# A change to a kernel

A Trainium2 kernel in Tile for eight cores. Each change is traced through the code before it is run; then its result is given, and at the end why.

## The inputs

From the reference program:

~~~python
D_MODEL = 1024
BATCH = 1
SEQ = 4096
DEPTH = 1
CHUNK = 64
Q_BLOCK = 128
FOX_HEADS = 8
FOX_HEAD_DIM = 64
FOX_WIDTH = FOX_HEADS * FOX_HEAD_DIM
RET_HEADS = 4
RET_HEAD_DIM = 128
RET_WIDTH = RET_HEADS * RET_HEAD_DIM
D_MIX = FOX_WIDTH + RET_WIDTH
SPLIT_SIZES = [FOX_WIDTH, FOX_WIDTH, FOX_WIDTH, FOX_WIDTH, FOX_HEADS, RET_WIDTH, RET_WIDTH, RET_WIDTH, RET_WIDTH]
D_IN = sum(SPLIT_SIZES)
ROPE_BASE = 10000.0
NORM_EPS = 1e-6
GN_EPS = 1e-5
kernel_name = "hybrid_fox_retention_block"
_drawn_inputs = setup_float32
def setup_float32(seed: int = 0) -> dict:
    key = jax.random.key(0)
    kx, kg1, kin, kfb, kout, kg2 = jax.random.split(key, 6)
    x = jax.random.normal(kx, (BATCH, SEQ, D_MODEL), jnp.float32)
    pre_norm_gain = 1.0 + 0.02 * jax.random.normal(kg1, (DEPTH, D_MODEL), jnp.float32)
    w_in = jax.random.normal(kin, (DEPTH, D_MODEL, D_IN), jnp.float32) * (D_MODEL ** -0.5)
    fox_forget_bias = jnp.linspace(1.0, 6.0, FOX_HEADS, dtype=jnp.float32)[None, :] + 0.01 * jax.random.normal(kfb, (DEPTH, FOX_HEADS), jnp.float32)
    w_out = jax.random.normal(kout, (DEPTH, D_MIX, D_MODEL), jnp.float32) * (D_MIX ** -0.5)
    post_norm_gain = 1.0 + 0.02 * jax.random.normal(kg2, (DEPTH, D_MODEL), jnp.float32)
    return {"x": x, "pre_norm_gain": pre_norm_gain, "w_in": w_in, "fox_forget_bias": fox_forget_bias, "w_out": w_out, "post_norm_gain": post_norm_gain}
def setup_float32(seed=0):
    import zlib
    import numpy as np
    out = dict(_drawn_inputs(seed))
    spreads = {}
    factors = {}
    for name, (base, spread) in spreads.items():
        noise = np.random.default_rng([zlib.crc32(name.encode()), seed]).standard_normal(out[name].shape)
        drawn = base * np.exp(spread * noise) if base else spread * noise
        out[name] = __import__('jax').numpy.asarray(drawn.astype(out[name].dtype))
    for name, factor in factors.items():
        out[name] = (out[name] * factor).astype(out[name].dtype)
    return out
def setup_inputs():
    return {k: jnp.asarray(v).astype(jnp.bfloat16) for k, v in setup_float32(0).items()}
~~~

## The kernel

This version passes the check below.

~~~python
import numpy as np
import ml_dtypes
import concourse.bass as bass
import concourse.tile as tile
from concourse import mybir
from concourse.kernels.custom_comms.mesh import (
    tile_mesh_allgather_device,
    tile_mesh_alltoall_device,
)
BF = mybir.dt.bfloat16
F32 = mybir.dt.float32
ACT = mybir.ActivationFunctionType
ALU = mybir.AluOpType
AX = mybir.AxisListType
GROUPS = [list(range(8))]
NP_BF = ml_dtypes.bfloat16
AXES = ("core_a", "core_b", "hbm")
VW = 70
def input_shard_spec():
    return {"x": (None, AXES, None)}
def _tables():
    lg = np.log1p(-np.exp(np.linspace(np.log(1.0 / 32), np.log(1.0 / 512), 4)))
    inv = 1.0 / (10000.0 ** (np.arange(64) / 64.0))
    ang = np.arange(4096)[:, None] * inv[None, :]
    cos, sin = np.cos(ang), np.sin(ang)
    rope = np.stack([cos, -sin, sin], 1).reshape(8, 4, 128, 3, 64).transpose(0, 2, 1, 3, 4)
    rope = np.ascontiguousarray(rope.reshape(8, 128, 768)).astype(NP_BF)
    i = np.arange(128)
    sc = 128.0 ** -0.5
    dec = np.zeros((128, 4, 4, 128))
    for h in range(4):
        for d in range(4):
            m = np.exp(lg[h] * np.abs(128 * d + i[None, :] - i[:, None]))
            if d == 0:
                m = m * ((i[:, None] // 64) <= (i[None, :] // 64))
            dec[:, h, d, :] = m * sc
    dec = dec.reshape(128, 2048).astype(NP_BF)
    loc = np.arange(512)
    qdec = np.exp(lg[:, None] * (loc[None, :] + 1.0))
    qdec = np.broadcast_to(qdec.reshape(1, 2048), (128, 2048)).astype(NP_BF)
    kdec = np.exp(lg[None, None, :] * (511.0 - (np.arange(4)[None, :, None] * 128 + i[:, None, None]))) * sc
    kdec = kdec.reshape(128, 16).astype(np.float32)
    wst = np.zeros((8, 8, 4))
    for r in range(8):
        for s in range(r):
            wst[r, s] = np.exp(lg * 512.0 * (r - 1 - s))
    wst = np.broadcast_to(wst.reshape(8, 1, 32), (8, 128, 32)).astype(np.float32)
    tri = (i[:, None] <= i[None, :]).astype(NP_BF)
    ident = np.eye(128).astype(NP_BF)
    neg = np.where(i[:, None] > i[None, :], -1e30, 0.0).astype(NP_BF)
    ones = np.ones((128, 128)).astype(NP_BF)
    blk = np.zeros((128, 2))
    blk[:64, 0] = 1
    blk[64:, 1] = 1
    cst = np.concatenate([tri, ident, neg, ones, blk.astype(NP_BF)], axis=1)
    return rope, dec, np.ascontiguousarray(qdec), kdec, np.ascontiguousarray(wst), cst
def kernel(tc, ins, outs):
    nc = tc.nc
    out = outs[0]
    rope_np, dec_np, qdec_np, kdec_np, wst_np, cst_np = _tables()
    rope_d = nc.inline_tensor(rope_np, name="ropetab")
    dec_d = nc.inline_tensor(dec_np, name="dectab")
    qdec_d = nc.inline_tensor(qdec_np, name="qdectab")
    kdec_d = nc.inline_tensor(kdec_np, name="kdectab")
    wst_d = nc.inline_tensor(wst_np, name="wsttab")
    cst_d = nc.inline_tensor(cst_np, name="csttab")
    x = ins["x"][0]
    w_in = ins["w_in"][0].rearrange("(k p) c -> p k c", p=128)
    w_out = ins["w_out"][0].rearrange("(k p) c -> p k c", p=128)
    pid = nc.sync.partition_id()
    from contextlib import ExitStack
    with ExitStack() as es:
        cp = es.enter_context(tc.sbuf_pool(name="const", bufs=1))
        wk = es.enter_context(tc.sbuf_pool(name="work", bufs=2))
        pp = es.enter_context(tc.sbuf_pool(name="pt", bufs=3))
        ps_s = es.enter_context(tc.psum_pool(name="ps_s", bufs=2))
        ps_a = es.enter_context(tc.psum_pool(name="ps_a", bufs=1))
        ps_g = es.enter_context(tc.psum_pool(name="ps_g", bufs=2))
        def T(name, shape, dt=BF, tag="", bufs=None):
            return cp.tile(shape, dt, name=name, tag=tag or name, bufs=bufs)
        xin = T("xin", [128, 4, 1024])
        for t in range(4):
            (nc.sync if t % 2 == 0 else nc.scalar).dma_start(out=xin[:, t, :], in_=x[t * 128:(t + 1) * 128, :])
        g1b = T("g1b", [128, 1024])
        nc.gpsimd.dma_start(out=g1b[:], in_=ins["pre_norm_gain"][0:1, :].partition_broadcast(128) if False else ins["pre_norm_gain"][0:1, :].broadcast_to([128, 1024]))
        cst = T("cst", [128, 514])
        nc.gpsimd.dma_start(out=cst[:], in_=cst_d[:, :])
        tri, ident, neg, ones, blk = cst[:, 0:128], cst[:, 128:256], cst[:, 256:384], cst[:, 384:512], cst[:, 512:514]
        def wload(name, c0, n, eng):
            t = T(name, [128, 8, n], tag="w" if n == 512 else "", bufs=4 if n == 512 else None)
            eng.dma_start(out=t[:], in_=w_in[:, :, c0:c0 + n])
            return t
        wfk = wload("wfk", 512, 512, nc.sync)
        wfq = wload("wfq", 0, 512, nc.sync)
        wfv = wload("wfv", 1024, 512, nc.sync)
        wff = wload("wff", 2048, 8, nc.gpsimd)
        fbb = T("fbb", [128, 8])
        nc.gpsimd.dma_start(out=fbb[:], in_=ins["fox_forget_bias"][0:1, :].broadcast_to([128, 8]))
        wrk = wload("wrk", 2568, 512, nc.sync)
        wrv = wload("wrv", 3080, 512, nc.sync)
        wrq = wload("wrq", 2056, 512, nc.sync)
        wfz = wload("wfz", 1536, 512, nc.sync)
        wrz = wload("wrz", 3592, 512, nc.sync)
        rope = T("rope", [128, 4, 3, 64])
        nc.sync.dma_start(out=rope[:], in_=rope_d[bass.ds(pid, 1)].rearrange("o p (t c d) -> p (o t) c d", t=4, c=3))
        wst = T("wst", [128, 8, 4], F32)
        nc.sync.dma_start(out=wst[:], in_=wst_d[bass.ds(pid, 1)].rearrange("o p (r h) -> p (o r) h", r=8))
        dec = T("dec", [128, 4, 512])
        nc.sync.dma_start(out=dec[:], in_=dec_d[:, :].rearrange("p (h c) -> p h c", h=4))
        qdec = T("qdec", [128, 4, 512])
        nc.sync.dma_start(out=qdec[:], in_=qdec_d[:, :].rearrange("p (h c) -> p h c", h=4))
        kdec = T("kdec", [128, 4, 4], F32)
        nc.sync.dma_start(out=kdec[:], in_=kdec_d[:, :].rearrange("p (t h) -> p t h", t=4))
        wo = T("wo", [128, 8, 1024])
        nc.sync.dma_start(out=wo[:], in_=w_out)
        g2b = T("g2b", [128, 1024])
        nc.sync.dma_start(out=g2b[:], in_=ins["post_norm_gain"][0:1, :].broadcast_to([128, 1024]))
        mhalf = T("mhalf", [128, 16], F32)
        nc.vector.memset(mhalf[:], -0.5)
        def rsqrt(o, i, n):
            nc.gpsimd.tensor_tensor(out=o, in0=i, in1=mhalf[:, 0:n], op=ALU.pow)
        xT = T("xT", [128, 8, 512])
        for t in range(4):
            sq = wk.tile([128, 1024], BF, name="sq", bufs=1)
            ssq = wk.tile([128, 1], F32, name="ssq")
            nc.scalar.activation(sq[:], xin[:, t, :], ACT.Square, accum_out=ssq[:])
            ms = wk.tile([128, 1], F32, name="ms")
            nc.vector.tensor_scalar(ms[:], ssq[:], 1.0 / 1024, 1e-6, op0=ALU.mult, op1=ALU.add)
            rstd = wk.tile([128, 1], F32, name="rstd")
            rsqrt(rstd[:], ms[:], 1)
            xs = wk.tile([128, 1024], BF, name="xs")
            nc.vector.scalar_tensor_tensor(out=xs[:], in0=xin[:, t, :], scalar=rstd[:], in1=g1b[:], op0=ALU.mult, op1=ALU.mult)
            pt = ps_g.tile([128, 8, 128], BF, name="g")
            for k in range(8):
                nc.tensor.transpose(pt[:, k, :], xs[:, k * 128:(k + 1) * 128], ident)
            if t % 2 == 0:
                nc.scalar.copy(out=xT[:, :, t * 128:(t + 1) * 128], in_=pt[:])
            else:
                nc.vector.tensor_copy(out=xT[:, :, t * 128:(t + 1) * 128], in_=pt[:])
        qk_send = T("qk_send", [64, 2, 8, 512], tag="big")
        QT = T("QT", [66, 8, 512])
        KT = T("KT", [66, 8, 512])
        nc.vector.memset(KT[64:66, :, :], 1.0)
        qs_prod = T("prod", [128, 3, 4, 512], tag="p12")
        for which, w in ((1, wfk), (0, wfq)):
            for m in range(4):
                p = ps_g.tile([128, 512], F32, name="g")
                for k in range(8):
                    nc.tensor.matmul(p[:], lhsT=w[:, k, m * 128:(m + 1) * 128], rhs=xT[:, k, :], start=(k == 0), stop=(k == 7))
                sc = 1.0 if which else 0.125
                nc.scalar.activation(qk_send[:, which, 2 * m, :], p[0:64, :], ACT.Copy, scale=sc)
                nc.vector.tensor_scalar(qk_send[:, which, 2 * m + 1, :], p[64:128, :], sc, None, op0=ALU.mult)
            tile_mesh_alltoall_device(tc, (KT if which else QT)[0:64], qk_send[:, which], replica_groups=GROUPS)
        for m in range(4):
            for e in range(2):
                h = 2 * m + e
                for kind, (a, b) in enumerate(((0, 1), (0, 0), (1, 1))):
                    nc.vector.tensor_tensor(out=qs_prod[64 * e:64 * e + 64, kind, m, :], in0=qk_send[:, a, h, :], in1=qk_send[:, b, h, :], op=ALU.mult)
        v_send = T("v_send", [128, 8, 4, VW], tag="vsz")
        nc.vector.memset(v_send[:, :, :, 64:65], 1.0)
        pf = ps_a.tile([128, 4, 8], F32, name="acc0")
        nc.vector.memset(pf[:], 0.0)
        for t in range(4):
            for k in range(8):
                nc.tensor.matmul(pf[:, t, :], lhsT=xT[:, k, t * 128:(t + 1) * 128], rhs=wff[:, k, :], start=False, stop=(k == 7), skip_group_check=True)
        for t in range(4):
            p = ps_g.tile([128, 512], F32, name="g")
            for k in range(8):
                nc.tensor.matmul(p[:], lhsT=xT[:, k, t * 128:(t + 1) * 128], rhs=wfv[:, k, :], start=(k == 0), stop=(k == 7))
            nc.scalar.copy(out=v_send[:, :, t, 0:64], in_=p[:].rearrange("p (h d) -> p h d", h=8))
        fl = T("fl", [128, 4, 8], F32)
        nc.vector.tensor_tensor(out=fl[:], in0=pf[:], in1=fbb[:].unsqueeze(1).broadcast_to([128, 4, 8]), op=ALU.add)
        fa = T("fa", [128, 32], F32)
        flf = fl[:].rearrange("p t h -> p (t h)")
        nc.scalar.activation(fa[:], flf, ACT.Abs)
        fe = T("fe", [128, 32], F32)
        nc.scalar.activation(fe[:], fa[:], ACT.Exp, scale=-1.0)
        fln = T("fln", [128, 32], F32)
        nc.scalar.activation(fln[:], fe[:], ACT.Ln, bias=1.0)
        logf = T("logf", [128, 4, 8], F32)
        nc.vector.scalar_tensor_tensor(out=logf[:].rearrange("p t h -> p (t h)"), in0=flf, scalar=0.0, in1=fln[:], op0=ALU.min, op1=ALU.subtract)
        lf_th = logf[:].rearrange("p t h -> p h t")
        nc.vector.tensor_copy(out=v_send[:, :, :, 68], in_=lf_th)
        nc.vector.tensor_tensor(out=v_send[:, :, :, 69], in0=lf_th, in1=v_send[:, :, :, 68], op=ALU.subtract)
        pn = ps_a.tile([128, 3, 4, 8], F32, name="acc1")
        for kind in range(3):
            for t in range(4):
                for m in range(4):
                    nc.tensor.matmul(pn[:, kind, t, 2 * m:2 * m + 2], lhsT=qs_prod[:, kind, m, t * 128:(t + 1) * 128], rhs=blk, start=True, stop=True, skip_group_check=True)
        for kind in range(3):
            nc.vector.tensor_copy(out=v_send[:, :, :, 65 + kind], in_=pn[:, kind].rearrange("p t h -> p h t"))
        Vr = T("Vr", [128, 32, VW])
        tile_mesh_alltoall_device(tc, Vr[:].rearrange("p (r t) c -> p r (t c)", r=8), v_send[:].rearrange("p r t c -> p r (t c)"), replica_groups=GROUPS)
        pc = ps_g.tile([128, 2, 32], F32, name="g")
        nc.vector.memset(pc[:], 0.0)
        for a, m in ((0, tri), (1, ones)):
            for c in (68, 69):
                nc.tensor.matmul(pc[:, a, :], lhsT=m, rhs=Vr[:, :, c], start=False, stop=(c == 69), skip_group_check=True)
        cc = T("cc", [128, 2, 32], F32)
        nc.vector.tensor_copy(out=cc[:], in_=pc[:])
        one32 = T("one32", [128, 32], F32)
        nc.vector.memset(one32[:], 1.0)
        incl = T("incl", [128, 32], F32)
        nc.vector.tensor_tensor_scan(out=incl[:], data0=one32[:], data1=cc[:, 1, :], initial=0.0, op0=ALU.mult, op1=ALU.add)
        cg = T("cg", [128, 32], F32)
        nc.vector.tensor_tensor(out=cg[:], in0=incl[:], in1=cc[:, 1, :], op=ALU.subtract)
        nc.vector.tensor_tensor(out=cg[:], in0=cg[:], in1=cc[:, 0, :], op=ALU.add)
        negc = T("negc", [128, 32], F32)
        nc.vector.tensor_scalar(negc[:], cg[:], -1.0, None, op0=ALU.mult)
        rr = T("rr", [128, 32], F32)
        nc.vector.tensor_tensor(out=rr[:], in0=cg[:], in1=Vr[:, :, 65], op=ALU.subtract)
        hl = T("hl", [128, 2, 32])
        nc.vector.tensor_copy(out=hl[:, 0, :], in_=rr[:])
        nc.vector.tensor_tensor(out=hl[:, 1, :], in0=rr[:], in1=hl[:, 0, :], op=ALU.subtract)
        pr = ps_g.tile([64, 128], BF, name="g")
        nc.tensor.transpose(pr[:], hl[:].rearrange("p a j -> p (a j)"), ident)
        rows = T("rows", [64, 128])
        nc.vector.tensor_copy(out=rows[:], in_=pr[:])
        for a in range(2):
            (nc.sync if a == 0 else nc.scalar).dma_start(
                out=QT[64 + a:65 + a].rearrange("o r (t i) -> o (r t) i", t=4),
                in_=rows[32 * a:32 * a + 32, :])
        o_recvs = []
        for b in range(4):
            acc0 = ps_a.tile([128, 4, 65], F32, name="acc0")
            acc1 = ps_a.tile([128, 4, 65], F32, name="acc1")
            nc.vector.memset(acc0[:], 0.0)
            nc.vector.memset(acc1[:], 0.0)
            accs = (acc0, acc1)
            for rj in range(8):
                for tj in range(4):
                    j = 4 * rj + tj
                    rm = rj if tj <= b else rj + 1
                    if rm > 7:
                        continue
                    st = ps_s.tile([128, 2, 512], F32, name="st")
                    lhs = KT[:, rj, tj * 128:(tj + 1) * 128]
                    for hf in range(2):
                        r0, r1 = max(rm, 4 * hf), 4 * hf + 4
                        if r0 >= r1:
                            continue
                        diag = tj == b and r0 <= rj < r1
                        nc.tensor.matmul(st[:, hf, (r0 - 4 * hf) * 128:512], lhsT=lhs, rhs=QT[:, r0:r1, b * 128:(b + 1) * 128], start=True, stop=not diag, skip_group_check=True)
                        if diag:
                            nc.tensor.matmul(st[:, hf, (rj - 4 * hf) * 128:(rj - 4 * hf + 1) * 128], lhsT=ident, rhs=neg, start=False, stop=True, skip_group_check=True)
                    P = pp.tile([128, 1024], BF, name="P")
                    nc.scalar.activation(P[:, rm * 128:1024], st[:].rearrange("p a c -> p (a c)")[:, rm * 128:1024], ACT.Exp, bias=negc[:, j:j + 1])
                    for r in range(rm, 8):
                        nc.tensor.matmul(accs[r // 4][:, r % 4, :], lhsT=P[:, r * 128:(r + 1) * 128], rhs=Vr[:, j, 0:65], start=False, stop=(j == 4 * r + b), skip_group_check=True)
            o_send = wk.tile([128, 8, 64], BF, name="o_send")
            for hf in range(2):
                rec = wk.tile([128, 4], F32, name="rec")
                nc.vector.reciprocal(rec[:], accs[hf][:, :, 64])
                nc.vector.tensor_tensor(out=o_send[:, 4 * hf:4 * hf + 4, :], in0=accs[hf][:, :, 0:64], in1=rec[:].unsqueeze(2).broadcast_to([128, 4, 64]), op=ALU.mult)
            o_recv = T(f"o_recv{b}", [128, 8, 64])
            tile_mesh_alltoall_device(tc, o_recv[:], o_send[:], replica_groups=GROUPS)
            o_recvs.append(o_recv)
        def proj_nat(w, t):
            p = ps_g.tile([128, 512], F32, name="g")
            for k in range(8):
                nc.tensor.matmul(p[:], lhsT=xT[:, k, t * 128:(t + 1) * 128], rhs=w[:, k, :], start=(k == 0), stop=(k == 7))
            return p
        def gate(w, name):
            g = T(name, [128, 4, 512], tag="kdz" if name == "szr" else "vsz")
            for t in range(4):
                p = proj_nat(w, t)
                th = wk.tile([128, 512], BF, name="th")
                nc.scalar.activation(th[:], p[:], ACT.Tanh, scale=0.5)
                nc.vector.scalar_tensor_tensor(out=g[:, t, :], in0=th[:], scalar=1.0, in1=p[:], op0=ALU.add, op1=ALU.mult)
            return g
        qT = T("qT", [128, 4, 512])
        kT = T("kT", [128, 4, 512])
        kd = T("kd", [128, 4, 512], tag="kdz")
        rv = T("rv", [128, 4, 512])
        for which, w in ((1, wrk), (0, wrq)):
            for t in range(4):
                p = proj_nat(w, t)
                p4 = p[:].rearrange("p (h c d) -> p h c d", h=4, c=2)
                a = wk.tile([128, 4, 2, 64], BF, name="rota")
                bb = wk.tile([128, 4, 2, 64], BF, name="rotb")
                for c in range(2):
                    nc.vector.tensor_tensor(out=a[:, :, c, :], in0=p4[:, :, c, :], in1=rope[:, t, 0:1, :].broadcast_to([128, 4, 64]), op=ALU.mult)
                    nc.vector.tensor_tensor(out=bb[:, :, c, :], in0=p4[:, :, 1 - c, :], in1=rope[:, t, 1 + c:2 + c, :].broadcast_to([128, 4, 64]), op=ALU.mult)
                rot = wk.tile([128, 512], BF, name="rot")
                nc.vector.tensor_tensor(out=rot[:], in0=a[:].rearrange("p h c d -> p (h c d)"), in1=bb[:].rearrange("p h c d -> p (h c d)"), op=ALU.add)
                if which:
                    nc.vector.tensor_tensor(out=kd[:, t, :].rearrange("p (h d) -> p h d", h=4), in0=rot[:].rearrange("p (h d) -> p h d", h=4), in1=kdec[:, t, :].unsqueeze(2).broadcast_to([128, 4, 128]), op=ALU.mult)
                pt = ps_g.tile([128, 4, 128], BF, name="g")
                for h in range(4):
                    nc.tensor.transpose(pt[:, h, :], rot[:, h * 128:(h + 1) * 128], ident)
                nc.vector.tensor_copy(out=(kT if which else qT)[:, :, t * 128:(t + 1) * 128], in_=pt[:])
            if which:
                for t in range(4):
                    p = proj_nat(wrv, t)
                    nc.vector.tensor_copy(out=rv[:, t, :], in_=p[:])
                pe = ps_g.tile([128, 4, 128], F32, name="g")
                nc.vector.memset(pe[:], 0.0)
                for t in range(4):
                    for h in range(4):
                        nc.tensor.matmul(pe[:, h, :], lhsT=kd[:, t, h * 128:(h + 1) * 128], rhs=rv[:, t, h * 128:(h + 1) * 128], start=False, stop=(t == 3), skip_group_check=True)
                e_send = T("e_send", [128, 512])
                nc.vector.tensor_copy(out=e_send[:], in_=pe[:].rearrange("p h d -> p (h d)"))
                e_all = T("e_all", [128, 8, 512], tag="w", bufs=4)
                tile_mesh_allgather_device(tc, e_all[:], e_send[:], "R p f -> S p R f", replica_groups=GROUPS)
        qg = T("qg", [128, 4, 512])
        nc.vector.tensor_tensor(out=qg[:], in0=qT[:], in1=qdec[:], op=ALU.mult)
        ew = e_all
        nc.vector.tensor_tensor(out=ew[:].rearrange("p r (h d) -> p (r h) d", h=4), in0=e_all[:].rearrange("p r (h d) -> p (r h) d", h=4), in1=wst[:].rearrange("p r h -> p (r h)").unsqueeze(2).broadcast_to([128, 32, 128]), op=ALU.mult)
        for n in (4, 2, 1):
            nc.vector.tensor_tensor(out=ew[:, 0:n, :], in0=ew[:, 0:n, :], in1=ew[:, n:2 * n, :], op=ALU.add)
        scd = T("scd", [128, 4, 1280], tag="p12")
        soff = (0, 512, 896, 1152)
        for h in range(4):
            for a in range(4):
                n = (4 - a) * 128
                p = ps_g.tile([128, 512], F32, name="g")
                nc.tensor.matmul(p[:, 0:n], lhsT=kT[:, h, a * 128:(a + 1) * 128], rhs=qT[:, h, a * 128:512], start=True, stop=True)
                nc.vector.tensor_tensor(out=scd[:, h, soff[a]:soff[a] + n], in0=p[:, 0:n], in1=dec[:, h, 0:n], op=ALU.mult)
        szr = gate(wrz, "szr")
        szf = gate(wfz, "szf")
        mixT = T("mixT", [128, 8, 512], tag="w", bufs=4)
        for t in range(4):
            p = ps_g.tile([128, 4, 128], F32, name="g")
            nc.vector.memset(p[:], 0.0)
            for h in range(4):
                for a in range(t + 1):
                    nc.tensor.matmul(p[:, h, :], lhsT=scd[:, h, soff[a] + (t - a) * 128:soff[a] + (t - a + 1) * 128], rhs=rv[:, a, h * 128:(h + 1) * 128], start=False, stop=False, skip_group_check=True)
                nc.tensor.matmul(p[:, h, :], lhsT=qg[:, h, t * 128:(t + 1) * 128], rhs=ew[:, 0, h * 128:(h + 1) * 128], start=False, stop=True, skip_group_check=True)
            oret = wk.tile([128, 4, 128], F32, name="oret")
            nc.vector.tensor_copy(out=oret[:], in_=p[:])
            st6 = wk.tile([128, 4, 6], F32, name="st6")
            mv = wk.tile([128, 4, 2], F32, name="mv")
            for h in range(4):
                nc.vector.bn_stats(st6[:, h, :], oret[:, h, :])
                nc.vector.bn_aggr(mv[:, h, :], st6[:, h, :])
            ve = wk.tile([128, 4], F32, name="ve")
            nc.vector.tensor_scalar(ve[:], mv[:, :, 1], 1.0, 1e-5, op0=ALU.mult, op1=ALU.add)
            rs = wk.tile([128, 4], F32, name="rs")
            rsqrt(rs[:], ve[:], 4)
            on = wk.tile([128, 512], BF, name="on")
            for h in range(4):
                nc.vector.tensor_scalar(on[:, h * 128:(h + 1) * 128], oret[:, h, :], mv[:, h, 0:1], rs[:, h:h + 1], op0=ALU.subtract, op1=ALU.mult)
            mr = wk.tile([128, 512], BF, name="mr")
            nc.vector.scalar_tensor_tensor(out=mr[:], in0=on[:], scalar=0.5, in1=szr[:, t, :], op0=ALU.mult, op1=ALU.mult)
            pt = ps_g.tile([128, 4, 128], BF, name="g")
            for h in range(4):
                nc.tensor.transpose(pt[:, h, :], mr[:, h * 128:(h + 1) * 128], ident)
            nc.vector.tensor_copy(out=mixT[:, 4:8, t * 128:(t + 1) * 128], in_=pt[:])
        for t in range(4):
            mf = wk.tile([128, 512], BF, name="mr")
            nc.vector.scalar_tensor_tensor(out=mf[:], in0=o_recvs[t][:].rearrange("p h d -> p (h d)"), scalar=0.5, in1=szf[:, t, :], op0=ALU.mult, op1=ALU.mult)
            pt = ps_g.tile([128, 4, 128], BF, name="g")
            for h in range(4):
                nc.tensor.transpose(pt[:, h, :], mf[:, h * 128:(h + 1) * 128], ident)
            nc.vector.tensor_copy(out=mixT[:, 0:4, t * 128:(t + 1) * 128], in_=pt[:])
            ph = []
            ss2 = wk.tile([128, 2], F32, name="ss2")
            for n in range(2):
                p = ps_g.tile([128, 512], F32, name="g")
                for e in (4, 5, 6, 7, 0, 1, 2, 3):
                    nc.tensor.matmul(p[:], lhsT=mixT[:, e, t * 128:(t + 1) * 128], rhs=wo[:, e, n * 512:(n + 1) * 512], start=(e == 4), stop=(e == 3))
                sq = wk.tile([128, 512], BF, name="sq", bufs=1)
                nc.scalar.activation(sq[:], p[:], ACT.Square, accum_out=ss2[:, n:n + 1])
                ph.append(p)
            ms = wk.tile([128, 1], F32, name="ms")
            nc.vector.tensor_tensor(out=ms[:], in0=ss2[:, 0:1], in1=ss2[:, 1:2], op=ALU.add)
            nc.vector.tensor_scalar(ms[:], ms[:], 1.0 / 1024, 1e-6, op0=ALU.mult, op1=ALU.add)
            rstd = wk.tile([128, 1], F32, name="rstd")
            rsqrt(rstd[:], ms[:], 1)
            y = wk.tile([128, 1024], BF, name="y")
            for n in range(2):
                yt = wk.tile([128, 512], F32, name="yt", bufs=1)
                s = slice(n * 512, (n + 1) * 512)
                nc.vector.scalar_tensor_tensor(out=yt[:], in0=ph[n][:], scalar=rstd[:], in1=g2b[:, s], op0=ALU.mult, op1=ALU.mult)
                nc.vector.tensor_tensor(out=y[:, s], in0=yt[:], in1=xin[:, t, s], op=ALU.add)
            y_all = T("y_all", [128, 8, 1024], tag="big")
            tile_mesh_allgather_device(tc, y_all[:], y[:], "R p f -> S p R f", replica_groups=GROUPS)
            ov = out[0].rearrange("(r t p) d -> t p r d", r=8, t=4)
            nc.sync.dma_start(out=ov[t], in_=y_all[:])
~~~

## The check

Each version is built for the chip and then run in the instruction-level simulator with its race detector on. The run must end, and the outputs must be finite and agree with the reference within bounds. A version can fail by a data race, a semaphore race, a deadlock, NaN or inf, wrong values, a read of memory that it has not written, or a refusal by the build. The simulator fills memory that was never written with NaN and refuses most reads of bytes that still belong to an earlier tile. Tile gives a tile its slot at its first write; tiles of one tag take their slots in the order in which the code first writes them, while other ready work may be reordered; a deadlock over slots is found when the kernel is built. The race detector takes semaphore waits and drains, with what follows from them, as order. Queue order serves between TensorE's matmuls and transposes, except in the row-tile case below; on another engine it does not order a compute instruction's write after an earlier compute instruction's read, whatever the distance. It also counts as data races, when nothing orders them, two engines on one PSUM bank and 32-partition quadrant, reads included; two matmuls from different row tiles of one tiling mode into one bank and quadrant; and two Pool instructions in which different Q7 cores both read or both write the same 16 partitions, the cores being counted from each operand's start partition. A wait on an engine's compute instruction covers its earlier compute instructions. Most reads of SBUF or PSUM bytes last written under another tensor's name are refused, padding included.

## Change 1, to the kernel above

~~~diff
--- before.py
+++ after.py
@@ -15,7 +15,7 @@
 GROUPS = [list(range(8))]
 NP_BF = ml_dtypes.bfloat16
 AXES = ("core_a", "core_b", "hbm")
-VW = 70
+VW = 68
 def input_shard_spec():
     return {"x": (None, AXES, None)}
 def _tables():
@@ -82,35 +82,35 @@
         for t in range(4):
             (nc.sync if t % 2 == 0 else nc.scalar).dma_start(out=xin[:, t, :], in_=x[t * 128:(t + 1) * 128, :])
         g1b = T("g1b", [128, 1024])
-        nc.gpsimd.dma_start(out=g1b[:], in_=ins["pre_norm_gain"][0:1, :].partition_broadcast(128) if False else ins["pre_norm_gain"][0:1, :].broadcast_to([128, 1024]))
+        nc.sync.dma_start(out=g1b[:], in_=ins["pre_norm_gain"][0:1, :].broadcast_to([128, 1024]))
         cst = T("cst", [128, 514])
-        nc.gpsimd.dma_start(out=cst[:], in_=cst_d[:, :])
-        tri, ident, neg, ones, blk = cst[:, 0:128], cst[:, 128:256], cst[:, 256:384], cst[:, 384:512], cst[:, 512:514]
+        nc.scalar.dma_start(out=cst[:], in_=cst_d[:, :])
+        tri, ident, neg, ones = cst[:, 0:128], cst[:, 128:256], cst[:, 256:384], cst[:, 384:512]
         def wload(name, c0, n, eng):
             t = T(name, [128, 8, n], tag="w" if n == 512 else "", bufs=4 if n == 512 else None)
             eng.dma_start(out=t[:], in_=w_in[:, :, c0:c0 + n])
             return t
-        wfk = wload("wfk", 512, 512, nc.sync)
-        wfq = wload("wfq", 0, 512, nc.sync)
         wfv = wload("wfv", 1024, 512, nc.sync)
         wff = wload("wff", 2048, 8, nc.gpsimd)
         fbb = T("fbb", [128, 8])
         nc.gpsimd.dma_start(out=fbb[:], in_=ins["fox_forget_bias"][0:1, :].broadcast_to([128, 8]))
+        wfk = wload("wfk", 512, 512, nc.sync)
+        wfq = wload("wfq", 0, 512, nc.sync)
         wrk = wload("wrk", 2568, 512, nc.sync)
+        rope = T("rope", [128, 4, 3, 64])
+        nc.sync.dma_start(out=rope[:], in_=rope_d[bass.ds(pid, 1)].rearrange("o p (t c d) -> p (o t) c d", t=4, c=3))
+        kdec = T("kdec", [128, 4, 4], F32)
+        nc.sync.dma_start(out=kdec[:], in_=kdec_d[:, :].rearrange("p (t h) -> p t h", t=4))
+        wst = T("wst", [128, 8, 4], F32)
+        nc.sync.dma_start(out=wst[:], in_=wst_d[bass.ds(pid, 1)].rearrange("o p (r h) -> p (o r) h", r=8))
         wrv = wload("wrv", 3080, 512, nc.sync)
         wrq = wload("wrq", 2056, 512, nc.sync)
-        wfz = wload("wfz", 1536, 512, nc.sync)
-        wrz = wload("wrz", 3592, 512, nc.sync)
-        rope = T("rope", [128, 4, 3, 64])
-        nc.sync.dma_start(out=rope[:], in_=rope_d[bass.ds(pid, 1)].rearrange("o p (t c d) -> p (o t) c d", t=4, c=3))
-        wst = T("wst", [128, 8, 4], F32)
-        nc.sync.dma_start(out=wst[:], in_=wst_d[bass.ds(pid, 1)].rearrange("o p (r h) -> p (o r) h", r=8))
         dec = T("dec", [128, 4, 512])
         nc.sync.dma_start(out=dec[:], in_=dec_d[:, :].rearrange("p (h c) -> p h c", h=4))
         qdec = T("qdec", [128, 4, 512])
         nc.sync.dma_start(out=qdec[:], in_=qdec_d[:, :].rearrange("p (h c) -> p h c", h=4))
-        kdec = T("kdec", [128, 4, 4], F32)
-        nc.sync.dma_start(out=kdec[:], in_=kdec_d[:, :].rearrange("p (t h) -> p t h", t=4))
+        wfz = wload("wfz", 1536, 512, nc.sync)
+        wrz = wload("wrz", 3592, 512, nc.sync)
         wo = T("wo", [128, 8, 1024])
         nc.sync.dma_start(out=wo[:], in_=w_out)
         g2b = T("g2b", [128, 1024])
@@ -121,9 +121,13 @@
             nc.gpsimd.tensor_tensor(out=o, in0=i, in1=mhalf[:, 0:n], op=ALU.pow)
         xT = T("xT", [128, 8, 512])
         for t in range(4):
-            sq = wk.tile([128, 1024], BF, name="sq", bufs=1)
             ssq = wk.tile([128, 1], F32, name="ssq")
-            nc.scalar.activation(sq[:], xin[:, t, :], ACT.Square, accum_out=ssq[:])
+            if t % 2 == 0:
+                sq = wk.tile([128, 1024], BF, name="sq", bufs=1)
+                nc.scalar.activation(sq[:], xin[:, t, :], ACT.Square, accum_out=ssq[:])
+            else:
+                sqv = wk.tile([128, 1024], BF, name="y")
+                nc.vector.scalar_tensor_tensor(out=sqv[:], in0=xin[:, t, :], scalar=1.0, in1=xin[:, t, :], op0=ALU.mult, op1=ALU.mult, accum_out=ssq[:])
             ms = wk.tile([128, 1], F32, name="ms")
             nc.vector.tensor_scalar(ms[:], ssq[:], 1.0 / 1024, 1e-6, op0=ALU.mult, op1=ALU.add)
             rstd = wk.tile([128, 1], F32, name="rstd")
@@ -133,41 +137,27 @@
             pt = ps_g.tile([128, 8, 128], BF, name="g")
             for k in range(8):
                 nc.tensor.transpose(pt[:, k, :], xs[:, k * 128:(k + 1) * 128], ident)
-            if t % 2 == 0:
+            if t < 3:
                 nc.scalar.copy(out=xT[:, :, t * 128:(t + 1) * 128], in_=pt[:])
             else:
                 nc.vector.tensor_copy(out=xT[:, :, t * 128:(t + 1) * 128], in_=pt[:])
-        qk_send = T("qk_send", [64, 2, 8, 512], tag="big")
         QT = T("QT", [66, 8, 512])
         KT = T("KT", [66, 8, 512])
-        nc.vector.memset(KT[64:66, :, :], 1.0)
-        qs_prod = T("prod", [128, 3, 4, 512], tag="p12")
-        for which, w in ((1, wfk), (0, wfq)):
-            for m in range(4):
-                p = ps_g.tile([128, 512], F32, name="g")
-                for k in range(8):
-                    nc.tensor.matmul(p[:], lhsT=w[:, k, m * 128:(m + 1) * 128], rhs=xT[:, k, :], start=(k == 0), stop=(k == 7))
-                sc = 1.0 if which else 0.125
-                nc.scalar.activation(qk_send[:, which, 2 * m, :], p[0:64, :], ACT.Copy, scale=sc)
-                nc.vector.tensor_scalar(qk_send[:, which, 2 * m + 1, :], p[64:128, :], sc, None, op0=ALU.mult)
-            tile_mesh_alltoall_device(tc, (KT if which else QT)[0:64], qk_send[:, which], replica_groups=GROUPS)
-        for m in range(4):
-            for e in range(2):
-                h = 2 * m + e
-                for kind, (a, b) in enumerate(((0, 1), (0, 0), (1, 1))):
-                    nc.vector.tensor_tensor(out=qs_prod[64 * e:64 * e + 64, kind, m, :], in0=qk_send[:, a, h, :], in1=qk_send[:, b, h, :], op=ALU.mult)
+        nc.gpsimd.memset(KT[64:66, :, :], 1.0)
+        def proj_nat(w, t):
+            p = ps_g.tile([128, 512], F32, name="g")
+            for k in range(8):
+                nc.tensor.matmul(p[:], lhsT=xT[:, k, t * 128:(t + 1) * 128], rhs=w[:, k, :], start=(k == 0), stop=(k == 7))
+            return p
         v_send = T("v_send", [128, 8, 4, VW], tag="vsz")
-        nc.vector.memset(v_send[:, :, :, 64:65], 1.0)
+        nc.gpsimd.memset(v_send[:, :, :, 64:68], 1.0)
         pf = ps_a.tile([128, 4, 8], F32, name="acc0")
         nc.vector.memset(pf[:], 0.0)
         for t in range(4):
             for k in range(8):
                 nc.tensor.matmul(pf[:, t, :], lhsT=xT[:, k, t * 128:(t + 1) * 128], rhs=wff[:, k, :], start=False, stop=(k == 7), skip_group_check=True)
-        for t in range(4):
-            p = ps_g.tile([128, 512], F32, name="g")
-            for k in range(8):
-                nc.tensor.matmul(p[:], lhsT=xT[:, k, t * 128:(t + 1) * 128], rhs=wfv[:, k, :], start=(k == 0), stop=(k == 7))
-            nc.scalar.copy(out=v_send[:, :, t, 0:64], in_=p[:].rearrange("p (h d) -> p h d", h=8))
+            p = proj_nat(wfv, t)
+            nc.vector.tensor_copy(out=v_send[:, :, t, 0:64], in_=p[:].rearrange("p (h d) -> p h d", h=8))
         fl = T("fl", [128, 4, 8], F32)
         nc.vector.tensor_tensor(out=fl[:], in0=pf[:], in1=fbb[:].unsqueeze(1).broadcast_to([128, 4, 8]), op=ALU.add)
         fa = T("fa", [128, 32], F32)
@@ -180,22 +170,61 @@
         logf = T("logf", [128, 4, 8], F32)
         nc.vector.scalar_tensor_tensor(out=logf[:].rearrange("p t h -> p (t h)"), in0=flf, scalar=0.0, in1=fln[:], op0=ALU.min, op1=ALU.subtract)
         lf_th = logf[:].rearrange("p t h -> p h t")
-        nc.vector.tensor_copy(out=v_send[:, :, :, 68], in_=lf_th)
-        nc.vector.tensor_tensor(out=v_send[:, :, :, 69], in0=lf_th, in1=v_send[:, :, :, 68], op=ALU.subtract)
-        pn = ps_a.tile([128, 3, 4, 8], F32, name="acc1")
-        for kind in range(3):
-            for t in range(4):
-                for m in range(4):
-                    nc.tensor.matmul(pn[:, kind, t, 2 * m:2 * m + 2], lhsT=qs_prod[:, kind, m, t * 128:(t + 1) * 128], rhs=blk, start=True, stop=True, skip_group_check=True)
-        for kind in range(3):
-            nc.vector.tensor_copy(out=v_send[:, :, :, 65 + kind], in_=pn[:, kind].rearrange("p t h -> p h t"))
+        nc.vector.tensor_copy(out=v_send[:, :, :, 65], in_=lf_th)
+        nc.vector.tensor_tensor(out=v_send[:, :, :, 66], in0=lf_th, in1=v_send[:, :, :, 65], op=ALU.subtract)
         Vr = T("Vr", [128, 32, VW])
         tile_mesh_alltoall_device(tc, Vr[:].rearrange("p (r t) c -> p r (t c)", r=8), v_send[:].rearrange("p r t c -> p r (t c)"), replica_groups=GROUPS)
+        qk_send = T("qk_send", [64, 2, 8, 512], tag="big")
+        for which, w in ((1, wfk), (0, wfq)):
+            for m in range(4):
+                p = ps_g.tile([128, 512], F32, name="g")
+                for k in range(8):
+                    nc.tensor.matmul(p[:], lhsT=w[:, k, m * 128:(m + 1) * 128], rhs=xT[:, k, :], start=(k == 0), stop=(k == 7))
+                sc = 1.0 if which else 0.125
+                nc.scalar.activation(qk_send[:, which, 2 * m, :], p[0:64, :], ACT.Copy, scale=sc)
+                nc.vector.tensor_scalar(qk_send[:, which, 2 * m + 1, :], p[64:128, :], sc, None, op0=ALU.mult)
+            tile_mesh_alltoall_device(tc, (KT if which else QT)[0:64], qk_send[:, which], replica_groups=GROUPS)
+        qT = T("qT", [128, 4, 512])
+        kT = T("kT", [128, 4, 512])
+        kd = T("kd", [128, 4, 512], tag="kdz")
+        rv = T("rv", [128, 4, 512])
+        def ret_qk(which, w, t):
+            p = proj_nat(w, t)
+            p4 = p[:].rearrange("p (h c d) -> p h c d", h=4, c=2)
+            a = wk.tile([128, 4, 2, 64], BF, name="rota")
+            bb = wk.tile([128, 4, 2, 64], BF, name="rotb")
+            for c in range(2):
+                nc.vector.tensor_tensor(out=a[:, :, c, :], in0=p4[:, :, c, :], in1=rope[:, t, 0:1, :].broadcast_to([128, 4, 64]), op=ALU.mult)
+                nc.vector.tensor_tensor(out=bb[:, :, c, :], in0=p4[:, :, 1 - c, :], in1=rope[:, t, 1 + c:2 + c, :].broadcast_to([128, 4, 64]), op=ALU.mult)
+            rot = wk.tile([128, 512], BF, name="rot")
+            nc.vector.tensor_tensor(out=rot[:], in0=a[:].rearrange("p h c d -> p (h c d)"), in1=bb[:].rearrange("p h c d -> p (h c d)"), op=ALU.add)
+            if which:
+                nc.vector.tensor_tensor(out=kd[:, t, :].rearrange("p (h d) -> p h d", h=4), in0=rot[:].rearrange("p (h d) -> p h d", h=4), in1=kdec[:, t, :].unsqueeze(2).broadcast_to([128, 4, 128]), op=ALU.mult)
+            return rot
+        def ret_tr(which, t, rot):
+            pt = ps_g.tile([128, 4, 128], BF, name="g")
+            for h in range(4):
+                nc.tensor.transpose(pt[:, h, :], rot[:, h * 128:(h + 1) * 128], ident)
+            nc.vector.tensor_copy(out=(kT if which else qT)[:, :, t * 128:(t + 1) * 128], in_=pt[:])
+        e_all = T("e_all", [128, 8, 512], tag="w", bufs=4)
+        for t in range(4):
+            rot = ret_qk(1, wrk, t)
+            p = proj_nat(wrv, t)
+            nc.scalar.copy(out=rv[:, t, :], in_=p[:])
+            ret_tr(1, t, rot)
+        pe = ps_a.tile([128, 4, 128], F32, name="acc1")
+        nc.vector.memset(pe[:], 0.0)
+        for t in range(4):
+            for h in range(4):
+                nc.tensor.matmul(pe[:, h, :], lhsT=kd[:, t, h * 128:(h + 1) * 128], rhs=rv[:, t, h * 128:(h + 1) * 128], start=False, stop=(t == 3), skip_group_check=True)
+        e_send = T("e_send", [128, 512])
+        nc.vector.tensor_copy(out=e_send[:], in_=pe[:].rearrange("p h d -> p (h d)"))
+        tile_mesh_allgather_device(tc, e_all[:], e_send[:], "R p f -> S p R f", replica_groups=GROUPS)
         pc = ps_g.tile([128, 2, 32], F32, name="g")
         nc.vector.memset(pc[:], 0.0)
         for a, m in ((0, tri), (1, ones)):
-            for c in (68, 69):
-                nc.tensor.matmul(pc[:, a, :], lhsT=m, rhs=Vr[:, :, c], start=False, stop=(c == 69), skip_group_check=True)
+            for c in (65, 66):
+                nc.tensor.matmul(pc[:, a, :], lhsT=m, rhs=Vr[:, :, c], start=False, stop=(c == 66), skip_group_check=True)
         cc = T("cc", [128, 2, 32], F32)
         nc.vector.tensor_copy(out=cc[:], in_=pc[:])
         one32 = T("one32", [128, 32], F32)
@@ -207,8 +236,14 @@
         nc.vector.tensor_tensor(out=cg[:], in0=cg[:], in1=cc[:, 0, :], op=ALU.add)
         negc = T("negc", [128, 32], F32)
         nc.vector.tensor_scalar(negc[:], cg[:], -1.0, None, op0=ALU.mult)
+        pn = ps_g.tile([128, 32], F32, name="g")
+        for r in range(0, 8, 2):
+            prod = wk.tile([64, 2, 512], BF, name="xs")
+            nc.vector.tensor_tensor(out=prod[:], in0=QT[0:64, r:r + 2, :], in1=KT[0:64, r:r + 2, :], op=ALU.mult)
+            for i in range(8):
+                nc.tensor.matmul(pn[:, 4 * r + i:4 * r + i + 1], lhsT=prod[:, i // 4, (i % 4) * 128:(i % 4 + 1) * 128], rhs=ones[0:64, 0:1], start=True, stop=True, skip_group_check=True)
         rr = T("rr", [128, 32], F32)
-        nc.vector.tensor_tensor(out=rr[:], in0=cg[:], in1=Vr[:, :, 65], op=ALU.subtract)
+        nc.vector.tensor_tensor(out=rr[:], in0=cg[:], in1=pn[:], op=ALU.subtract)
         hl = T("hl", [128, 2, 32])
         nc.vector.tensor_copy(out=hl[:, 0, :], in_=rr[:])
         nc.vector.tensor_tensor(out=hl[:, 1, :], in0=rr[:], in1=hl[:, 0, :], op=ALU.subtract)
@@ -220,33 +255,39 @@
             (nc.sync if a == 0 else nc.scalar).dma_start(
                 out=QT[64 + a:65 + a].rearrange("o r (t i) -> o (r t) i", t=4),
                 in_=rows[32 * a:32 * a + 32, :])
-        o_recvs = []
-        for b in range(4):
+        o_recvs = [None] * 4
+        def attention(b):
             acc0 = ps_a.tile([128, 4, 65], F32, name="acc0")
             acc1 = ps_a.tile([128, 4, 65], F32, name="acc1")
             nc.vector.memset(acc0[:], 0.0)
             nc.vector.memset(acc1[:], 0.0)
             accs = (acc0, acc1)
-            for rj in range(8):
-                for tj in range(4):
-                    j = 4 * rj + tj
-                    rm = rj if tj <= b else rj + 1
-                    if rm > 7:
+            late = None
+            def av(j, rm, P):
+                for r in range(rm, 8):
+                    nc.tensor.matmul(accs[r // 4][:, r % 4, :], lhsT=P[:, r * 128:(r + 1) * 128], rhs=Vr[:, j, 0:65], start=False, stop=(j == 4 * r + b), skip_group_check=True)
+            for j in range(32):
+                rj, tj = divmod(j, 4)
+                rm = rj if tj <= b else rj + 1
+                if rm > 7:
+                    continue
+                st = ps_s.tile([128, 2, 512], F32, name="st")
+                lhs = KT[:, rj, tj * 128:(tj + 1) * 128]
+                for hf in range(2):
+                    r0, r1 = max(rm, 4 * hf), 4 * hf + 4
+                    if r0 >= r1:
                         continue
-                    st = ps_s.tile([128, 2, 512], F32, name="st")
-                    lhs = KT[:, rj, tj * 128:(tj + 1) * 128]
-                    for hf in range(2):
-                        r0, r1 = max(rm, 4 * hf), 4 * hf + 4
-                        if r0 >= r1:
-                            continue
-                        diag = tj == b and r0 <= rj < r1
-                        nc.tensor.matmul(st[:, hf, (r0 - 4 * hf) * 128:512], lhsT=lhs, rhs=QT[:, r0:r1, b * 128:(b + 1) * 128], start=True, stop=not diag, skip_group_check=True)
-                        if diag:
-                            nc.tensor.matmul(st[:, hf, (rj - 4 * hf) * 128:(rj - 4 * hf + 1) * 128], lhsT=ident, rhs=neg, start=False, stop=True, skip_group_check=True)
-                    P = pp.tile([128, 1024], BF, name="P")
-                    nc.scalar.activation(P[:, rm * 128:1024], st[:].rearrange("p a c -> p (a c)")[:, rm * 128:1024], ACT.Exp, bias=negc[:, j:j + 1])
-                    for r in range(rm, 8):
-                        nc.tensor.matmul(accs[r // 4][:, r % 4, :], lhsT=P[:, r * 128:(r + 1) * 128], rhs=Vr[:, j, 0:65], start=False, stop=(j == 4 * r + b), skip_group_check=True)
+                    diag = tj == b and r0 <= rj < r1
+                    nc.tensor.matmul(st[:, hf, (r0 - 4 * hf) * 128:512], lhsT=lhs, rhs=QT[:, r0:r1, b * 128:(b + 1) * 128], start=True, stop=not diag, skip_group_check=True)
+                    if diag:
+                        nc.tensor.matmul(st[:, hf, (rj - 4 * hf) * 128:(rj - 4 * hf + 1) * 128], lhsT=ident, rhs=neg, start=False, stop=True, skip_group_check=True)
+                P = pp.tile([128, 1024], BF, name="P")
+                nc.scalar.activation(P[:, rm * 128:1024], st[:].rearrange("p a c -> p (a c)")[:, rm * 128:1024], ACT.Exp, bias=negc[:, j:j + 1])
+                if late:
+                    av(*late)
+                late = (j, rm, P)
+                yield (8 - rm) * (66 + 36)
+            av(*late)
             o_send = wk.tile([128, 8, 64], BF, name="o_send")
             for hf in range(2):
                 rec = wk.tile([128, 4], F32, name="rec")
@@ -254,72 +295,25 @@
                 nc.vector.tensor_tensor(out=o_send[:, 4 * hf:4 * hf + 4, :], in0=accs[hf][:, :, 0:64], in1=rec[:].unsqueeze(2).broadcast_to([128, 4, 64]), op=ALU.mult)
             o_recv = T(f"o_recv{b}", [128, 8, 64])
             tile_mesh_alltoall_device(tc, o_recv[:], o_send[:], replica_groups=GROUPS)
-            o_recvs.append(o_recv)
-        def proj_nat(w, t):
-            p = ps_g.tile([128, 512], F32, name="g")
-            for k in range(8):
-                nc.tensor.matmul(p[:], lhsT=xT[:, k, t * 128:(t + 1) * 128], rhs=w[:, k, :], start=(k == 0), stop=(k == 7))
-            return p
-        def gate(w, name):
-            g = T(name, [128, 4, 512], tag="kdz" if name == "szr" else "vsz")
-            for t in range(4):
-                p = proj_nat(w, t)
-                th = wk.tile([128, 512], BF, name="th")
-                nc.scalar.activation(th[:], p[:], ACT.Tanh, scale=0.5)
-                nc.vector.scalar_tensor_tensor(out=g[:, t, :], in0=th[:], scalar=1.0, in1=p[:], op0=ALU.add, op1=ALU.mult)
-            return g
-        qT = T("qT", [128, 4, 512])
-        kT = T("kT", [128, 4, 512])
-        kd = T("kd", [128, 4, 512], tag="kdz")
-        rv = T("rv", [128, 4, 512])
-        for which, w in ((1, wrk), (0, wrq)):
-            for t in range(4):
-                p = proj_nat(w, t)
-                p4 = p[:].rearrange("p (h c d) -> p h c d", h=4, c=2)
-                a = wk.tile([128, 4, 2, 64], BF, name="rota")
-                bb = wk.tile([128, 4, 2, 64], BF, name="rotb")
-                for c in range(2):
-                    nc.vector.tensor_tensor(out=a[:, :, c, :], in0=p4[:, :, c, :], in1=rope[:, t, 0:1, :].broadcast_to([128, 4, 64]), op=ALU.mult)
-                    nc.vector.tensor_tensor(out=bb[:, :, c, :], in0=p4[:, :, 1 - c, :], in1=rope[:, t, 1 + c:2 + c, :].broadcast_to([128, 4, 64]), op=ALU.mult)
-                rot = wk.tile([128, 512], BF, name="rot")
-                nc.vector.tensor_tensor(out=rot[:], in0=a[:].rearrange("p h c d -> p (h c d)"), in1=bb[:].rearrange("p h c d -> p (h c d)"), op=ALU.add)
-                if which:
-                    nc.vector.tensor_tensor(out=kd[:, t, :].rearrange("p (h d) -> p h d", h=4), in0=rot[:].rearrange("p (h d) -> p h d", h=4), in1=kdec[:, t, :].unsqueeze(2).broadcast_to([128, 4, 128]), op=ALU.mult)
-                pt = ps_g.tile([128, 4, 128], BF, name="g")
-                for h in range(4):
-                    nc.tensor.transpose(pt[:, h, :], rot[:, h * 128:(h + 1) * 128], ident)
-                nc.vector.tensor_copy(out=(kT if which else qT)[:, :, t * 128:(t + 1) * 128], in_=pt[:])
-            if which:
-                for t in range(4):
-                    p = proj_nat(wrv, t)
-                    nc.vector.tensor_copy(out=rv[:, t, :], in_=p[:])
-                pe = ps_g.tile([128, 4, 128], F32, name="g")
-                nc.vector.memset(pe[:], 0.0)
-                for t in range(4):
-                    for h in range(4):
-                        nc.tensor.matmul(pe[:, h, :], lhsT=kd[:, t, h * 128:(h + 1) * 128], rhs=rv[:, t, h * 128:(h + 1) * 128], start=False, stop=(t == 3), skip_group_check=True)
-                e_send = T("e_send", [128, 512])
-                nc.vector.tensor_copy(out=e_send[:], in_=pe[:].rearrange("p h d -> p (h d)"))
-                e_all = T("e_all", [128, 8, 512], tag="w", bufs=4)
-                tile_mesh_allgather_device(tc, e_all[:], e_send[:], "R p f -> S p R f", replica_groups=GROUPS)
-        qg = T("qg", [128, 4, 512])
-        nc.vector.tensor_tensor(out=qg[:], in0=qT[:], in1=qdec[:], op=ALU.mult)
-        ew = e_all
-        nc.vector.tensor_tensor(out=ew[:].rearrange("p r (h d) -> p (r h) d", h=4), in0=e_all[:].rearrange("p r (h d) -> p (r h) d", h=4), in1=wst[:].rearrange("p r h -> p (r h)").unsqueeze(2).broadcast_to([128, 32, 128]), op=ALU.mult)
-        for n in (4, 2, 1):
-            nc.vector.tensor_tensor(out=ew[:, 0:n, :], in0=ew[:, 0:n, :], in1=ew[:, n:2 * n, :], op=ALU.add)
+            o_recvs[b] = o_recv
+        szr = T("szr", [128, 4, 512], tag="kdz")
+        szf = T("szf", [128, 4, 512], tag="vsz")
+        mixT = T("mixT", [128, 8, 512], tag="w", bufs=4)
         scd = T("scd", [128, 4, 1280], tag="p12")
         soff = (0, 512, 896, 1152)
-        for h in range(4):
-            for a in range(4):
-                n = (4 - a) * 128
-                p = ps_g.tile([128, 512], F32, name="g")
-                nc.tensor.matmul(p[:, 0:n], lhsT=kT[:, h, a * 128:(a + 1) * 128], rhs=qT[:, h, a * 128:512], start=True, stop=True)
-                nc.vector.tensor_tensor(out=scd[:, h, soff[a]:soff[a] + n], in0=p[:, 0:n], in1=dec[:, h, 0:n], op=ALU.mult)
-        szr = gate(wrz, "szr")
-        szf = gate(wfz, "szf")
-        mixT = T("mixT", [128, 8, 512], tag="w", bufs=4)
-        for t in range(4):
+        qg = T("qg", [128, 4, 512])
+        ew = e_all
+        def gate(w, g, t):
+            p = proj_nat(w, t)
+            th = wk.tile([128, 512], BF, name="th")
+            nc.scalar.activation(th[:], p[:], ACT.Tanh, scale=0.5)
+            nc.vector.scalar_tensor_tensor(out=g[:, t, :], in0=th[:], scalar=1.0, in1=p[:], op0=ALU.add, op1=ALU.mult)
+        def to_mixT(src, e0, t):
+            pt = ps_g.tile([128, 4, 128], BF, name="g")
+            for h in range(4):
+                nc.tensor.transpose(pt[:, h, :], src[:, h * 128:(h + 1) * 128], ident)
+            nc.vector.tensor_copy(out=mixT[:, e0:e0 + 4, t * 128:(t + 1) * 128], in_=pt[:])
+        def ret_out(t):
             p = ps_g.tile([128, 4, 128], F32, name="g")
             nc.vector.memset(p[:], 0.0)
             for h in range(4):
@@ -342,17 +336,11 @@
                 nc.vector.tensor_scalar(on[:, h * 128:(h + 1) * 128], oret[:, h, :], mv[:, h, 0:1], rs[:, h:h + 1], op0=ALU.subtract, op1=ALU.mult)
             mr = wk.tile([128, 512], BF, name="mr")
             nc.vector.scalar_tensor_tensor(out=mr[:], in0=on[:], scalar=0.5, in1=szr[:, t, :], op0=ALU.mult, op1=ALU.mult)
-            pt = ps_g.tile([128, 4, 128], BF, name="g")
-            for h in range(4):
-                nc.tensor.transpose(pt[:, h, :], mr[:, h * 128:(h + 1) * 128], ident)
-            nc.vector.tensor_copy(out=mixT[:, 4:8, t * 128:(t + 1) * 128], in_=pt[:])
-        for t in range(4):
+            return mr
+        def out_tile(t):
             mf = wk.tile([128, 512], BF, name="mr")
             nc.vector.scalar_tensor_tensor(out=mf[:], in0=o_recvs[t][:].rearrange("p h d -> p (h d)"), scalar=0.5, in1=szf[:, t, :], op0=ALU.mult, op1=ALU.mult)
-            pt = ps_g.tile([128, 4, 128], BF, name="g")
-            for h in range(4):
-                nc.tensor.transpose(pt[:, h, :], mf[:, h * 128:(h + 1) * 128], ident)
-            nc.vector.tensor_copy(out=mixT[:, 0:4, t * 128:(t + 1) * 128], in_=pt[:])
+            to_mixT(mf, 0, t)
             ph = []
             ss2 = wk.tile([128, 2], F32, name="ss2")
             for n in range(2):
@@ -377,3 +365,49 @@
             tile_mesh_allgather_device(tc, y_all[:], y[:], "R p f -> S p R f", replica_groups=GROUPS)
             ov = out[0].rearrange("(r t p) d -> t p r d", r=8, t=4)
             nc.sync.dma_start(out=ov[t], in_=y_all[:])
+        def fillers():
+            for t in range(4):
+                rot = ret_qk(0, wrq, t)
+                yield 2100
+                ret_tr(0, t, rot)
+                yield 260
+            nc.vector.tensor_tensor(out=qg[:], in0=qT[:], in1=qdec[:], op=ALU.mult)
+            for h in range(4):
+                for a in range(4):
+                    n = (4 - a) * 128
+                    p = ps_g.tile([128, 512], F32, name="g")
+                    nc.tensor.matmul(p[:, 0:n], lhsT=kT[:, h, a * 128:(a + 1) * 128], rhs=qT[:, h, a * 128:512], start=True, stop=True)
+                    nc.vector.tensor_tensor(out=scd[:, h, soff[a]:soff[a] + n], in0=p[:, 0:n], in1=dec[:, h, 0:n], op=ALU.mult)
+                    yield n / 1.95
+            nc.vector.tensor_tensor(out=ew[:].rearrange("p r (h d) -> p (r h) d", h=4), in0=e_all[:].rearrange("p r (h d) -> p (r h) d", h=4), in1=wst[:].rearrange("p r h -> p (r h)").unsqueeze(2).broadcast_to([128, 32, 128]), op=ALU.mult)
+            for n in (4, 2, 1):
+                nc.vector.tensor_tensor(out=ew[:, 0:n, :], in0=ew[:, 0:n, :], in1=ew[:, n:2 * n, :], op=ALU.add)
+            for t in range(4):
+                gate(wrz, szr, t)
+                yield 2100
+                mr = ret_out(t)
+                yield (t + 2) * 280
+                gate(wfz, szf, t)
+                yield 2100
+                to_mixT(mr, 4, t)
+                yield 260
+        fl_it = fillers()
+        budget = 0.0
+        cnt = 0
+        for b in range(4):
+            for c in attention(b):
+                cnt += 1
+                if b > 0 and cnt == 29 + 29 // 2 + 30 * (b - 1):
+                    out_tile(b - 1)
+                    budget -= 4500
+                budget += c * 0.85
+                while budget > 0 and fl_it is not None:
+                    d = next(fl_it, None)
+                    if d is None:
+                        fl_it = None
+                        break
+                    budget -= d
+        if fl_it is not None:
+            for _ in fl_it:
+                pass
+        out_tile(3)
~~~

### Trace

1. Hunks in order.
- `VW` goes from 70 to 68, affecting `v_send` and `Vr`.
- `g1b` moves to the sync queue and `cst` to the scalar queue; `blk` goes.
- Weight loads on tag "w" are reordered, and `rope`, `kdec`, `wst` load before `wrv`.
- Odd `t` squares on VectorE into `sqv` (tag "y").
- The K/Q projection moves after V, and `qs_prod` goes.
- The memsets of `KT[64:66]` and of `v_send` from column 64 move from VectorE to GpSimd, the latter widened from `64:65` to `64:68`.
- Log-forget columns become 65 and 66. The retention K side runs early, with `pe` on tag "acc1".
- `pn` is now computed from QT and KT, with `prod` on tag "xs".
- Attention becomes a generator with delayed AV. Gates and retention output become fillers driven by `budget`.

2. Tag "w", four slots. First writes run wfv, wfk, wfq, wrk, wrv, wrq, wfz, wrz, e_all, mixT. wrv needs wfv released, by `proj_nat(wfv, t)`. wrq needs wfk, wfz needs wfq, wrz needs wrk. The ninth, e_all, is first written by the allgather, after the loop that ends wrk and wrv. The tenth, mixT, is first written in `to_mixT(mr, 4, 0)`, after all four `ret_qk(0, wrq, t)`. Does a needed load sit behind a blocked one on sync? `rope` and `kdec`, needed to release wrk, precede wrv; dec and qdec follow wrq, which needs only the K projection. No cycle.

3. Other tags. "vsz": v_send is sent before szf's first write. "kdz": kd is last read by `pe`, before `gate(wrz, szr, 0)`. "big": qk_send is sent before y_all. "acc1": `pe` is 2 KiB, one bank, copied to e_send before attention. PSUM stays 4 + 2 + 2 banks. SBUF does not grow: `prod` is gone, and the new tiles reuse "y" and "xs" at 2048 bytes.

4. Does `out_tile(b - 1)` read szf or mixT before the fillers write them? The yields per b are 29, 30, 31, 32, so the triggers 43, 73, 103 lie inside b = 1, 2, 3. One unit is 102 × 0.85 = 86.7. b = 0 gives 36 + 3 × 28 = 120 units, b = 1 128, b = 2 136.
- At cnt 42: 120 + 83 = 203 units, 17600. Cost before `to_mixT(mr, 4, 0)`: 9440 + 2625.6 + 2100 + 560 + 2100 = 16825.6. It has run.
- At cnt 72: 248 + 86 = 334 units, 28958. Cost before the t = 1 copy: 22125.6 + 4500 = 26625.6. It has run.
- At cnt 102: 384 + 84 = 468 units, 40576. Cost before t = 2: 27705.6 + 9000 = 36705.6. It has run.
- `out_tile(3)` follows the drain. `o_recvs[b]` is set when the generator ends, before the next block starts. The margin is thin only for t = 0, and it holds.

5. Is the new `pn` in the right order? Column `4 * r + i` reads block r + i//4, tile i%4, which is 4·rj + tj, the order of `cg`. `ones[0:64, 0:1]` and `prod` both start at partition 0 with K = 64. Each `start=True` clears bits in the bank, not data, and each column is written once. `in0=QT[0:64, ...]` and `in1=KT[0:64, ...]` share a start quadrant. QT carries the 0.125 scale as qk_send did, so the diagonal agrees with the old column 65.

6. Columns of `Vr`: 64 holds ones, 65 the rounded log, 66 the remainder, 67 an unread one. The `pc` loop reads 65 and 66, and AV reads 0:65. All are written in v_send before the exchange. The VectorE writes of 65 and 66 overlap the GpSimd memset, so Tile tracks that pair.

7. Delayed AV: `late` holds P(j) until the Exp of j + 1, so two P tiles are live against three slots; the final `av(*late)` takes the last. Tag "mr": a held mr and one mf fit two slots. In `out_tile` the two `ph` tiles take both "g" slots after `pt` is copied, and no filler keeps a "g" tile over a yield.

8. `scalar_tensor_tensor(..., accum_out=ssq[:])` must sum the products. The Trainium skill does not say what reduction this form uses; its output is fp32, and xin is read twice from one quadrant. Nothing printed points to a fault.

9. The two Pool memsets: `nc.gpsimd.memset(KT[64:66, :, :], 1.0)` then `nc.gpsimd.memset(v_send[:, :, :, 64:68], 1.0)`. All earlier computing Pool work was `rsqrt`, on operands starting at partition 0. Counted from the operand's start partition, core 0 writes KT's partitions 64 and 65. In the v_send memset core 4 writes partitions 64 to 79. Different Q7 cores therefore both write the same 16 partitions, which the check names as a data race. Since that rule also covers two reads, it does not ask for equal bytes.

10. Does anything order the two? KT and v_send are different tensors, and both memsets are first writes into fresh slots ("KT" has one tile; v_send is the first of "vsz"). So there is no RAW, WAR or WAW edge, and neither needs a wait on the other. The Trainium skill's GPSIMD page says consecutive Pool instructions are no barrier between the cores: each core starts the next instruction once its own share is done. Queue order therefore does not help. Core 0 has 2 partitions × 4096 elements to write, while core 4 has only padding work in KT's memset and can go straight on to v_send.

11. Could the scheduler put another instruction between them? The alternative neighbour is a `rsqrt`, which writes `rstd` on 128 partitions with core 4 on partitions 64 to 79, so the same clash arises. Its wait is on VectorE's `ms`, which does not depend on KT's memset. A later `rsqrt` can be ordered through xs, whose wait on Pool covers earlier Pool work, but the direct neighbour of KT's memset has no such chain. In the old code this memset was on VectorE, and no Pool computation started off partition 0.

12. Weighing. Slots, filler budget, indices and PSUM use close. The unordered Pool writes of step 9 remain, on any schedule that follows the printed dependencies; only a wait inserted unseen by Tile for Q7 cores would remove them. The accumulate form of step 8 is a lesser doubt. The forecast is a data race between the KT memset and a neighbouring Pool write.

Verdict before the run: it fails with a data race (chance of passing: 40 in 100).

### Result

The version passed the check.

## Why change 1 passed

A near version read memory that it had not written, or went out of bounds:

~~~text
concourse.bass_interp.WorkerFailure: Worker process crashed during simulation: 5 (exit code 1)
Worker 5 raised RuntimeError: Attempt to read data for sbuf tensor v_send_239 (id: 50) accessed memory that's partially uninitialized
~~~

From that version to this one:

~~~diff
--- before.py
+++ after.py
@@ -151,5 +151,5 @@
             return p
         v_send = T("v_send", [128, 8, 4, VW], tag="vsz")
-        nc.gpsimd.memset(v_send[:, :, :, 64:65], 1.0)
+        nc.gpsimd.memset(v_send[:, :, :, 64:68], 1.0)
         pf = ps_a.tile([128, 4, 8], F32, name="acc0")
         nc.vector.memset(pf[:], 0.0)
~~~

The near version broke at the unused column of `v_send`. With `VW = 68` its columns run 0 to 67, and the exchange sends all of them through `v_send[:].rearrange("p r t c -> p r (t c)")`.

Columns 0 to 63 come from `v_send[:, :, t, 0:64]` over the four `t`. Column 65 gets the rounded log and 66 its remainder. Column 64 is the ones column. Nothing computes column 67, and after the exchange nothing uses it, since `pc` takes 65 and 66 and AV takes `0:65`. The exchange still reads it as a source.

`nc.gpsimd.memset(v_send[:, :, :, 64:68], 1.0)` writes it. The near version wrote only `64:65`, and its run stopped with `v_send_239` "partially uninitialized". The message names the tensor but not the reader; the exchange is the only printed instruction that reads column 67 of `v_send`, and 65 and 66 have their VectorE writers in both versions. The rule comes from the check: no read of unwritten memory.

Later VectorE writes replace 65 and 66; Tile tracks that overlap. In the earlier kernel with `VW = 70`, `65 + kind` filled 65 to 67 and the log copies filled 68 and 69, so a memset of 64 alone sufficed.

The trace in hindsight. Steps 10 to 12 went wrong. They took `nc.gpsimd.memset(KT[64:66, :, :], 1.0)` and the `v_send` memset as an unordered pair because no data edge joins them. The absence of a wait was assumed, though no printed line shows the generated waits. The core counting of step 9 was right, since cores go from the operand's start partition, and the pair does match the check's wording. The pass means that the pair was ordered or not counted; which, the run does not say. The GPSIMD page's own warning concerns reading what another core wrote. These two write different tensors, and neither reads the other's bytes. This pass settles nothing about the chip.

Step 6 visited the true place. Its "an unread one" holds for column 67 of `Vr`, but the exchange reads that column of `v_send`. The step said all columns were written without naming the `64:68` memset as the only writer of 67, which the printed slices show. The sums in step 4 recount correctly.

To carry over. When a change narrows a packed tensor and drops the producers of some columns, list the writer of every column that a whole-tensor send reads, including a column that no receiver uses.
